# A change to a kernel

A Trainium2 kernel in Tile. Each change is traced through the code before it is run; then its result is given, and at the end why.

## The inputs

From the reference program:

~~~python
D_MODEL = 2048
BATCH = 1
SEQ = 256
DEPTH = 1
MIX_WIDTH = D_MODEL
CHUNK = 128
SGU_HEADS = 8
SGU_WIDTH = MIX_WIDTH // 2
SGU_HEAD_DIM = SGU_WIDTH // SGU_HEADS
RET_HEADS = 8
RET_WIDTH = MIX_WIDTH - SGU_WIDTH
RET_HEAD_DIM = RET_WIDTH // RET_HEADS
IN_WIDTH = 2 * SGU_WIDTH + 4 * RET_WIDTH
D_FF = ((8 * D_MODEL // 3 + 255) // 256) * 256
ROPE_BASE = 10000.0
EPS = 1e-6
kernel_name = "hybrid_sgu_retention_block"
_first_inputs = setup_inputs
_narrow_inputs = setup_inputs
_drawn_inputs = setup_inputs
def setup_inputs(seed: int = 0) -> dict:
    key = jax.random.key(seed)
    ks = jax.random.split(key, 18)
    f = jnp.float32
    n = lambda k, shape, s: jax.random.normal(k, shape, f) * s
    return {
        "x": jax.random.normal(ks[0], (BATCH, SEQ, D_MODEL), f),
        "norm1_g": 1.0 + n(ks[1], (DEPTH, D_MODEL), 0.02),
        "w_in": n(ks[2], (DEPTH, D_MODEL, IN_WIDTH), D_MODEL ** -0.5),
        "sgu_ln_g": 1.0 + n(ks[3], (DEPTH, SGU_HEADS, SGU_HEAD_DIM), 0.02),
        "sgu_ln_b": n(ks[4], (DEPTH, SGU_HEADS, SGU_HEAD_DIM), 0.02),
        "w_spatial": n(ks[5], (DEPTH, SGU_HEADS, CHUNK, CHUNK), CHUNK ** -0.5),
        "b_spatial": 1.0 + n(ks[6], (DEPTH, SGU_HEADS, CHUNK), 0.02),
        "ret_gn_g": 1.0 + n(ks[7], (DEPTH, RET_HEADS, RET_HEAD_DIM), 0.02),
        "ret_gn_b": n(ks[8], (DEPTH, RET_HEADS, RET_HEAD_DIM), 0.02),
        "w_out": n(ks[9], (DEPTH, MIX_WIDTH, D_MODEL), MIX_WIDTH ** -0.5),
        "norm2_g": 1.0 + n(ks[10], (DEPTH, D_MODEL), 0.02),
        "w_gate": n(ks[11], (DEPTH, D_MODEL, D_FF), D_MODEL ** -0.5),
        "w_up": n(ks[12], (DEPTH, D_MODEL, D_FF), D_MODEL ** -0.5),
        "w_down": n(ks[13], (DEPTH, D_FF, D_MODEL), D_FF ** -0.5),
        "final_norm_g": 1.0 + n(ks[14], (D_MODEL,), 0.02),
    }
def setup_inputs(seed=0):
    import zlib
    import numpy as np
    out = dict(_first_inputs(seed))
    spreads = {}
    factors = {'sgu_ln_g': 7.903,
     'sgu_ln_b': 7.821,
     'b_spatial': 5.05,
     'ret_gn_g': 8.0,
     'ret_gn_b': 8.0,
     'norm2_g': 5.061,
     'final_norm_g': 2.783}
    for name, (base, spread) in spreads.items():
        noise = np.random.default_rng([zlib.crc32(name.encode()), seed]).standard_normal(out[name].shape)
        drawn = base * np.exp(spread * noise) if base else spread * noise
        out[name] = __import__('jax').numpy.asarray(drawn.astype(out[name].dtype))
    for name, factor in factors.items():
        out[name] = (out[name] * factor).astype(out[name].dtype)
    return out
def setup_inputs(seed=0):
    out = dict(_narrow_inputs(seed))
    wider = {'sgu_ln_g': 4.13,
     'sgu_ln_b': 4.11,
     'b_spatial': 3.97,
     'ret_gn_g': 4.27,
     'ret_gn_b': 4.52,
     'final_norm_g': 3.13}
    for name, times in wider.items():
        mean = out[name].mean()
        out[name] = (mean + times * (out[name] - mean)).astype(out[name].dtype)
    return out
def setup_inputs(seed=0):
    import zlib
    import numpy as np
    out = dict(_drawn_inputs(seed))
    spreads = {}
    factors = {}
    for name, (base, spread) in spreads.items():
        noise = np.random.default_rng([zlib.crc32(name.encode()), seed]).standard_normal(out[name].shape)
        drawn = base * np.exp(spread * noise) if base else spread * noise
        out[name] = __import__('jax').numpy.asarray(drawn.astype(out[name].dtype))
    for name, factor in factors.items():
        out[name] = (out[name] * factor).astype(out[name].dtype)
    return out
~~~

## The kernel

This version passes the check below.

~~~python
import itertools
from contextlib import ExitStack
import concourse.bass as bass
import concourse.tile as tile
from concourse import mybir
from concourse._compat import with_exitstack
F32 = mybir.dt.float32
F32R = mybir.dt.float32r
I32 = mybir.dt.int32
AF = mybir.ActivationFunctionType
ALU = mybir.AluOpType
PSUM = bass.MemoryType.PSUM
P = 128
S = 256
NT = S // P
D = 2048
KD = D // P
H = 8
SGU = 1024
DFF = 5632
KF = DFF // P
NC = 512
HC = NC // P
NF = DFF // NC
EPS = 1e-6
PAD_BIG = 480
PAD_BASE = 40
SEVEN_GU = (1, 3, 5)
WARM = 10
@with_exitstack
def block_kernel(ctx: ExitStack, tc: tile.TileContext, a: dict, out: bass.AP):
    nc = tc.nc
    big = ctx.enter_context(tc.tile_pool(name="big", bufs=1))
    wp = ctx.enter_context(tc.tile_pool(name="wp", bufs=3))
    base = ctx.enter_context(tc.tile_pool(name="base", bufs=1))
    acc = ctx.enter_context(tc.tile_pool(name="acc", bufs=4, space=PSUM))
    sm = ctx.enter_context(tc.tile_pool(name="sm", bufs=4, space=PSUM))
    def mm(o, l, r, start, stop):
        nc.tensor.matmul(o, lhsT=l, rhs=r, start=start, stop=stop)
    def split(src, cols, step):
        parts = []
        for c in range(0, cols, step):
            hi = wp.tile([P, step], F32R, name="hi", bufs=4, padded_shape=[P, 1024])
            lo = wp.tile([P, step], F32R, name="lo", bufs=4, padded_shape=[P, 1024])
            nc.scalar.copy(hi, src[:, c:c + step])
            nc.vector.tensor_tensor(out=lo, in0=src[:, c:c + step], in1=hi.bitcast(F32), op=ALU.subtract)
            parts.append((hi, lo))
        return parts
    def load_piece(src, step=1024):
        raw = wp.tile([P, 2048], F32, name="raw", bufs=3)
        nc.sync.dma_start(raw, src)
        return split(raw, 2048, step)
    def rsqrt(v, n, pool):
        t = pool.tile([P, n], I32, name="rs_t", bufs=2, padded_shape=[P, 8])
        y = pool.tile([P, n], I32, name="rs_y", bufs=2, padded_shape=[P, 8])
        w = pool.tile([P, n], F32, name="rs_w", bufs=2, padded_shape=[P, 8])
        nc.vector.tensor_single_scalar(t, v.bitcast(I32), 1, op=ALU.logical_shift_right)
        nc.vector.tensor_scalar(out=y, in0=t, scalar1=-1.0, scalar2=float(0x5F3759DF), op0=ALU.mult, op1=ALU.add)
        yf = y.bitcast(F32)
        for i in range(3):
            r = pool.tile([P, n], F32, name="rs_r", bufs=6, padded_shape=[P, 8])
            nc.vector.tensor_tensor(out=w, in0=yf, in1=yf, op=ALU.mult)
            nc.vector.scalar_tensor_tensor(out=w, in0=w, scalar=-0.5, in1=v, op0=ALU.mult, op1=ALU.mult)
            nc.vector.scalar_tensor_tensor(out=r, in0=w, scalar=1.5, in1=yf, op0=ALU.add, op1=ALU.mult)
            yf = r
        return yf
    def row_rstd(parts, pool):
        n = parts.shape[1]
        v = pool.tile([P, 1], F32, name="rs_v", bufs=2)
        nc.vector.tensor_reduce(out=v, in_=parts[:, 0:n - 1], op=ALU.add, axis=mybir.AxisListType.X)
        nc.vector.tensor_scalar(out=v, in0=v, scalar1=1.0 / D, scalar2=EPS, op0=ALU.mult, op1=ALU.add)
        w = pool.tile([P, 1], F32, name="rs_u", bufs=2)
        nc.vector.tensor_scalar(
            out=w, in0=parts[:, n - 1:n], scalar1=1.0 / D, scalar2=v, op0=ALU.mult, op1=ALU.add)
        return rsqrt(w, 1, pool)
    big.tile([P, PAD_BIG], F32, name="pad_big")
    base.tile([P, PAD_BASE], F32, name="pad_base")
    x_sb = [big.tile([P, D], F32, name=f"x{n}") for n in range(NT)]
    hT = [big.tile([P, 4, 2 * S], F32R, name=f"hT{i}") for i in range(4)]
    mT = [big.tile([P, 4, 2 * S], F32R, name=f"mT{i}") for i in range(4)]
    head = base.tile([P, 2 * KD + 2 * S], F32, name="head")
    cols = head[:, 0:2 * KD]
    ident = base.tile([P, P], F32, name="ident")
    ones = base.tile([P, P], F32, name="ones")
    sq1 = base.tile([P, NT, 4], F32, name="sq1")
    sq2 = base.tile([P, NT, 4], F32, name="sq2")
    sq3 = base.tile([P, NT, 4], F32, name="sq3")
    def gemm_tok(lT, pieces, order, todo=(), apart=0):
        ps = [acc.tile([P, NC], F32, name="acc") for _ in range(NT)]
        todo = dict(todo)
        k_first, k_last = 4 * order[0], 4 * order[-1] + 3
        def row_tile(n, ks):
            for k, wh, wl in ks:
                ah = lT[k // 4][:, k % 4, n * P:(n + 1) * P]
                al = lT[k // 4][:, k % 4, S + n * P:S + (n + 1) * P]
                mm(ps[n], ah, wh, k == k_first, False)
                mm(ps[n], ah, wl, False, False)
                mm(ps[n], al, wh, False, k == k_last)
        kept = []
        for i, g in enumerate(order):
            for f in todo.get(i, ()):
                f()
            parts = pieces(g)
            per = 4 // len(parts)
            ks = [
                (4 * g + per * j + q, hi[:, q * NC:(q + 1) * NC], lo[:, q * NC:(q + 1) * NC])
                for j, (hi, lo) in enumerate(parts) for q in range(per)
            ]
            if i < len(order) - apart:
                for k in ks:
                    for n in range(NT):
                        row_tile(n, [k])
            else:
                kept += ks
        if kept:
            for n in range(NT):
                row_tile(n, kept)
        return ps
    p1 = ExitStack()
    mix = p1.enter_context(tc.tile_pool(name="mix", bufs=1))
    nc.vector.memset(ones, 1.0)
    for _ in range(WARM):
        ps = sm.tile([P, NC], F32, name="sm")
        mm(ps[:, 0:P], ones, ones, True, True)
    warm = mix.tile([P, 1], F32, name="warm")
    nc.scalar.activation(warm, ones[:, 0:1], AF.Silu)
    def work():
        return mix.tile([P, NC], F32, name="work", bufs=22)
    def const8():
        return mix.tile([P, H, P], F32, name="const8", bufs=2)
    first = []
    for g in range(4):
        raw = wp.tile([P, 2048], F32, name="raw", bufs=3)
        xt = [work() for _ in range(2)]
        for j in range(2):
            if g == 0 and j == 0:
                nc.sync.dma_start(head, a["head"])
                xt[0] = head[:, 2 * KD:2 * KD + 2 * S]
            else:
                nc.sync.dma_start(xt[j], a["xT"][2 * g + j])
            if g == 0:
                for c in range(2 * j, 2 * j + 2):
                    nc.sync.dma_start(raw[:, c * NC:(c + 1) * NC], a["w_in"][0, g][:, c * NC:(c + 1) * NC])
        if g > 0:
            nc.sync.dma_start(raw, a["w_in"][0, g])
        if g == 0:
            first += split(raw[:, 0:NC], NC, NC)
        for q in range(4):
            k = 4 * g + q
            src = xt[q // 2][:, q % 2 * S:(q % 2 + 1) * S]
            nc.scalar.activation(hT[g][:, q, 0:S], src, AF.Copy, scale=cols[:, k:k + 1])
            nc.vector.scalar_tensor_tensor(
                out=hT[g][:, q, S:2 * S], in0=src, scalar=cols[:, k:k + 1],
                in1=hT[g][:, q, 0:S].bitcast(F32), op0=ALU.mult, op1=ALU.subtract)
            if g == 0 and q < 3:
                first += split(raw[:, (q + 1) * NC:(q + 2) * NC], NC, NC)
        if g > 0:
            first.append(split(raw, 2048, NC if g == 1 else 1024))
    first = [first[0:4]] + first[4:]
    csn = mix.tile([P, NT, 2, 64], F32, name="csn")
    wsT, xi = const8(), const8()
    tril = mix.tile([P, P], F32, name="tril")
    vecs = mix.tile([P, 2 * H], F32, name="vecs")
    bs, zeta = vecs[:, 0:H], vecs[:, H:2 * H]
    gains = {}
    def load_x():
        for n in range(NT):
            nc.sync.dma_start(x_sb[n], a["x"][n * P:(n + 1) * P])
        nc.sync.dma_start(csn, a["csn"])
    def load_gains(i):
        gains[i] = mix.tile([P, 2, SGU], F32, name="gains")
        nc.sync.dma_start(gains[i], a["gains"][2 * i:2 * i + 2].partition_broadcast(P))
    def load_sgu():
        nc.sync.dma_start(wsT, a["wsT"])
        nc.sync.dma_start(tril, a["tril"])
        nc.sync.dma_start(vecs, a["vecs"])
        nc.gpsimd.tensor_tensor(out=wsT, in0=wsT, in1=tril.unsqueeze(1).broadcast_to([P, H, P]), op=ALU.mult)
    def load_xi():
        nc.sync.dma_start(ident, a["ident"])
        nc.sync.dma_start(xi, a["xi"].partition_broadcast(P))
    def load_decay():
        st["decay"] = const8()
        nc.sync.dma_start(st["decay"], a["decay"])
    def sumsq(src, dst):
        junk = wp.tile([P, NC], mybir.dt.bfloat16, name="junk", bufs=1)
        nc.scalar.activation(junk, src, AF.Square, accum_out=dst)
    rstd1, cosr, sinr, nsinr = [], [], [], []
    def stats1():
        for n in range(NT):
            for c in range(4):
                sumsq(x_sb[n][:, c * NC:(c + 1) * NC], sq1[:, n, c:c + 1])
            r = base.tile([P, 1], F32, name=f"rstd1_{n}")
            nc.vector.tensor_copy(r, row_rstd(sq1[:, n, :], base))
            rstd1.append(r)
            for lst, src, f in ((cosr, csn[:, n, 0, :], 1.0), (sinr, csn[:, n, 1, :], 1.0), (nsinr, csn[:, n, 1, :], -1.0)):
                t = mix.tile([P, 64], F32, name=f"rot{len(cosr)}{len(sinr)}{len(nsinr)}")
                nc.vector.tensor_scalar(out=t, in0=src, scalar1=r, scalar2=f, op0=ALU.mult, op1=ALU.mult)
                lst.append(t)
    def w_in_pieces(c):
        if c == 0:
            return lambda g: first[g]
        return lambda g: load_piece(a["w_in"][c, g])
    def heads(t):
        return t.rearrange("p (h d) -> p h d", h=HC)
    def norm_heads(src, dst, gi, half):
        st = mix.tile([P, HC, 6], F32, name="st", bufs=2)
        mv = mix.tile([P, HC, 2], F32, name="mv", bufs=2)
        v = mix.tile([P, HC], F32, name="var", bufs=2)
        for h in range(HC):
            nc.vector.bn_stats(out=st[:, h, :], in_=src[:, h * P:(h + 1) * P])
        for h in range(HC):
            nc.vector.bn_aggr(out=mv[:, h, :], in_=st[:, h, :])
        nc.vector.tensor_scalar(out=v, in0=mv[:, :, 1], scalar1=EPS, scalar2=None, op0=ALU.add)
        r = rsqrt(v, HC, mix)
        for h in range(HC):
            nc.vector.tensor_scalar(
                out=dst[:, h * P:(h + 1) * P], in0=src[:, h * P:(h + 1) * P],
                scalar1=mv[:, h, 0:1], scalar2=r[:, h:h + 1], op0=ALU.subtract, op1=ALU.mult)
        cs = slice(half * NC, (half + 1) * NC)
        nc.gpsimd.tensor_tensor(out=dst, in0=dst, in1=gains[gi][:, 0, cs], op=ALU.mult)
        nc.gpsimd.tensor_tensor(out=dst, in0=dst, in1=gains[gi][:, 1, cs], op=ALU.add)
    st = {}
    def scaled(ps, n):
        t = work()
        nc.scalar.activation(t, ps, AF.Copy, scale=rstd1[n])
        return t
    def evac_vs(half, ps):
        for n in range(NT):
            st["vs", half, n] = scaled(ps[n], n)
    def norm_vs(half):
        for n in range(NT):
            t = st["vs", half, n]
            norm_heads(t, t, 0, half)
    def evac_rot(key, half, ps):
        for n in range(NT):
            t = work()
            u = work()
            shape = [P, HC, 2, 64]
            p4, t4, u4 = (z.rearrange("p (h e d) -> p h e d", h=HC, e=2) for z in (ps[n], t, u))
            nc.vector.tensor_tensor(
                out=t4, in0=p4, in1=cosr[n].unsqueeze(1).unsqueeze(1).broadcast_to(shape), op=ALU.mult)
            half_shape = [P, HC, 64]
            nc.vector.tensor_tensor(
                out=u4[:, :, 0, :], in0=p4[:, :, 1, :], in1=nsinr[n].unsqueeze(1).broadcast_to(half_shape), op=ALU.mult)
            nc.vector.tensor_tensor(
                out=u4[:, :, 1, :], in0=p4[:, :, 0, :], in1=sinr[n].unsqueeze(1).broadcast_to(half_shape), op=ALU.mult)
            nc.gpsimd.tensor_tensor(out=t, in0=t, in1=u, op=ALU.add)
            st[key, half, n] = t
    def evac_vr(half, ps):
        for n in range(NT):
            t = scaled(ps[n], n)
            st["vr", half, n] = t
        z = work()
        nc.gpsimd.tensor_tensor(
            out=heads(z), in0=heads(st["vr", half, 0]),
            in1=zeta[:, half * HC:(half + 1) * HC].unsqueeze(2).broadcast_to([P, HC, P]), op=ALU.mult)
        st["vz", half] = z
    def evac_g(half, ps):
        for n in range(NT):
            t = work()
            nc.scalar.activation(t, ps[n], AF.Silu, scale=rstd1[n])
            nc.vector.tensor_tensor(out=t, in0=t, in1=st["on", half, n], op=ALU.mult)
            st["y", H // HC + half, n] = t
    def evac_u(half, ps):
        for n in range(NT):
            t = work()
            nc.vector.scalar_tensor_tensor(
                out=t, in0=ps[n], scalar=rstd1[n], in1=st["mb", half, n], op0=ALU.mult, op1=ALU.mult)
            st["y", half, n] = t
    def sgu(half):
        for n in range(NT):
            ps = sm.tile([P, NC], F32, name="sm")
            v = st["vs", half, n]
            for h in range(HC):
                mm(ps[:, h * P:(h + 1) * P], wsT[:, half * HC + h, :], v[:, h * P:(h + 1) * P], True, True)
            t = work()
            nc.vector.tensor_tensor(
                out=heads(t), in0=heads(ps),
                in1=bs[:, half * HC:(half + 1) * HC].unsqueeze(2).broadcast_to([P, HC, P]), op=ALU.add)
            st["mb", half, n] = t
    def turn(key, half):
        for n in range(NT):
            ps = sm.tile([P, NC], F32, name="sm")
            src = st[key, half, n]
            for h in range(HC):
                nc.tensor.transpose(ps[:, h * P:(h + 1) * P], src[:, h * P:(h + 1) * P], ident)
            t = work()
            nc.scalar.copy(t, ps)
            st[key + "T", half, n] = t
            if key == "q" and n == 1:
                t = work()
                nc.vector.tensor_tensor(
                    out=heads(t), in0=heads(ps), in1=xi[:, half * HC:(half + 1) * HC, :], op=ALU.mult)
                st["qx", half] = t
    def scores(half):
        for n in range(NT):
            ps = sm.tile([P, NC], F32, name="sm")
            q, k = st["qT", half, n], st["kT", half, n]
            for h in range(HC):
                hs = slice(h * P, (h + 1) * P)
                mm(ps[:, hs], k[:, hs], q[:, hs], True, True)
            t = work()
            nc.vector.tensor_tensor(
                out=heads(t), in0=heads(ps), in1=st["decay"][:, half * HC:(half + 1) * HC, :], op=ALU.mult)
            st["sc", half, n] = t
        ps = sm.tile([P, NC], F32, name="sm")
        for h in range(HC):
            hs = slice(h * P, (h + 1) * P)
            mm(ps[:, hs], st["k", half, 0][:, hs], st["vz", half][:, hs], True, True)
        t = work()
        nc.scalar.copy(t, ps)
        st["kv", half] = t
    def attend(half):
        for n in range(NT):
            ps = sm.tile([P, NC], F32, name="sm")
            for h in range(HC):
                hs = slice(h * P, (h + 1) * P)
                mm(ps[:, hs], st["sc", half, n][:, hs], st["vr", half, n][:, hs], True, n == 0)
                if n == 1:
                    mm(ps[:, hs], st["qx", half][:, hs], st["kv", half][:, hs], False, True)
            t = work()
            norm_heads(ps, t, 1, half)
            st["on", half, n] = t
    def turn_y(quarter):
        for n in range(NT):
            ps = sm.tile([P, NC], F32, name="sm")
            src = st["y", quarter, n]
            for h in range(HC):
                nc.tensor.transpose(ps[:, h * P:(h + 1) * P], src[:, h * P:(h + 1) * P], ident)
            hi = mT[quarter][:, :, n * P:(n + 1) * P]
            lo = mT[quarter][:, :, S + n * P:S + (n + 1) * P]
            nc.scalar.copy(hi, heads(ps))
            nc.vector.tensor_tensor(out=lo, in0=heads(ps), in1=hi.bitcast(F32), op=ALU.subtract)
    plan = [
        (lambda ps: evac_vs(0, ps), {}),
        (lambda ps: evac_vs(1, ps), {2: [load_x], 3: [stats1]}),
        (lambda ps: evac_rot("q", 0, ps), {1: [lambda: load_gains(0), lambda: norm_vs(0)], 2: [load_sgu], 3: [load_xi]}),
        (lambda ps: evac_rot("k", 0, ps), {0: [lambda: norm_vs(1)], 1: [lambda: sgu(0)], 2: [lambda: turn("q", 0)]}),
        (lambda ps: evac_vr(0, ps), {0: [lambda: sgu(1)], 1: [load_decay], 2: [lambda: turn("k", 0)], 3: [lambda: load_gains(1)]}),
        (lambda ps: evac_rot("q", 1, ps), {2: [lambda: scores(0)]}),
        (lambda ps: evac_rot("k", 1, ps), {2: [lambda: attend(0), lambda: turn("q", 1)]}),
        (lambda ps: evac_vr(1, ps), {2: [lambda: turn("k", 1)]}),
        (lambda ps: evac_g(0, ps), {2: [lambda: scores(1)]}),
        (lambda ps: evac_g(1, ps), {2: [lambda: attend(1), lambda: turn_y(2)]}),
        (lambda ps: evac_u(0, ps), {2: [lambda: turn_y(3)]}),
        (lambda ps: evac_u(1, ps), {2: [lambda: turn_y(0)]}),
    ]
    waiting = None
    for i, (evac, todo) in enumerate(plan):
        if i == 1:
            todo[3].append(waiting)
        ps = gemm_tok(hT, w_in_pieces(i), range(4), todo)
        if i == 0:
            waiting = lambda ps=ps, evac=evac: evac(ps)
        else:
            evac(ps)
    h2 = hT
    def residual1(c, n, ps, sq):
        xs = x_sb[n][:, c * NC:(c + 1) * NC]
        nc.vector.tensor_tensor(out=xs, in0=ps, in1=xs, op=ALU.add)
        sumsq(xs, sq[:, n, c:c + 1])
    def residual(c, ps, sq):
        for n in range(NT):
            residual1(c, n, ps[n], sq)
    def sums_of(x11, x12, x21, x22, dst):
        t = ff.tile([P, 4, P], F32, name="sums", bufs=1)
        nc.vector.tensor_tensor(out=t[:, 0, :], in0=x21, in1=x22, op=ALU.add)
        nc.vector.tensor_tensor(out=t[:, 1, :], in0=x21, in1=x11, op=ALU.subtract)
        nc.vector.tensor_tensor(out=t[:, 2, :], in0=t[:, 0, :], in1=x11, op=ALU.subtract)
        nc.vector.tensor_tensor(out=t[:, 3, :], in0=x12, in1=t[:, 2, :], op=ALU.subtract)
        nc.scalar.copy(dst[:, 0, :, :], t)
        nc.vector.tensor_tensor(out=dst[:, 1, :, :], in0=t, in1=dst[:, 0, :, :].bitcast(F32), op=ALU.subtract)
    def turn_x(c):
        for half in range(2):
            ps = sm.tile([P, NC], F32, name="sm")
            for j in range(2):
                k = 4 * c + 2 * half + j
                for n in range(NT):
                    nc.tensor.transpose(
                        ps[:, j * S + n * P:j * S + (n + 1) * P], x_sb[n][:, k * P:(k + 1) * P], ident)
            for j in range(2):
                k = 4 * c + 2 * half + j
                g2 = cols[:, KD + k:KD + k + 1]
                src = ps[:, j * S:(j + 1) * S]
                nc.scalar.activation(h2[c][:, 2 * half + j, 0:S], src, AF.Copy, scale=g2)
                nc.vector.scalar_tensor_tensor(
                    out=h2[c][:, 2 * half + j, S:2 * S], in0=src, scalar=g2,
                    in1=h2[c][:, 2 * half + j, 0:S].bitcast(F32), op0=ALU.mult, op1=ALU.subtract)
            p = 2 * c + half
            if p in SEVEN_GU:
                hf = ff.tile([P, 2, S], F32, name="hf", bufs=1)
                for j in range(2):
                    g2 = cols[:, KD + 2 * p + j:KD + 2 * p + j + 1]
                    nc.scalar.activation(hf[:, j, :], ps[:, j * S:(j + 1) * S], AF.Copy, scale=g2)
                sums_of(hf[:, 0, 0:P], hf[:, 1, 0:P], hf[:, 0, P:], hf[:, 1, P:], h2s[p])
    for c in range(4):
        todo = {3: [lambda: turn_y(1)]} if c == 0 else {2: [lambda: turn_x(c - 1)]}
        ps = gemm_tok(mT, lambda g: load_piece(a["w_out"][c, g]), [2, 3, 0, 1], todo)
        residual(c, ps, sq2)
        if c == 0:
            p1.close()
            ff = ctx.enter_context(tc.tile_pool(name="ff", bufs=1))
            h2s = {p: ff.tile([P, 2, 4, P], F32R, name=f"h2s{p}") for p in SEVEN_GU}
    af = [ff.tile([P, 4, S], F32, name=f"af{j}") for j in range(NF)]
    rstd2 = []
    def pair_classic(src):
        return load_piece(src)
    odd = itertools.count()
    def pair_seven(src):
        raw = wp.tile([P, 2048], F32, name="raw", bufs=3)
        nc.sync.dma_start(raw, src)
        b12, b22, b21 = raw[:, 0:NC], raw[:, 2 * NC:3 * NC], raw[:, 3 * NC:]
        t = big.tile([P, 4 * NC], F32, name=f"mT{next(odd) % 2}")
        t13, t24 = t[:, 0:2 * NC], t[:, 2 * NC:]
        (plain,) = split(raw[:, NC:3 * NC], 2 * NC, 2 * NC)
        nc.vector.tensor_tensor(
            out=t13.rearrange("p (b c) -> p b c", b=2), in0=b12.unsqueeze(1).broadcast_to([P, 2, NC]),
            in1=raw[:, NC:3 * NC].rearrange("p (b c) -> p b c", b=2), op=ALU.subtract)
        nc.vector.tensor_tensor(out=t24[:, 0:NC], in0=b22, in1=t13[:, 0:NC], op=ALU.subtract)
        nc.vector.tensor_tensor(out=t24[:, NC:], in0=b21, in1=t24[:, 0:NC], op=ALU.subtract)
        (one,) = split(t13, 2 * NC, 2 * NC)
        (last,) = split(b21, NC, NC)
        (two,) = split(t24, 2 * NC, 2 * NC)
        cut = lambda part, h: tuple(x[:, h * NC:(h + 1) * NC] for x in part)
        return {1: cut(plain, 0), 3: cut(plain, 1), 5: cut(one, 0), 7: cut(one, 1),
                6: cut(two, 0), 4: cut(two, 1), 2: cut(last, 0)}
    def three(bank, left, right, start, stop):
        (lh, ll), (rh, rl) = left, right
        mm(bank, lh, rh, start, False)
        mm(bank, lh, rl, False, False)
        mm(bank, ll, rh, False, stop)
    odd_quad = itertools.count()
    def quad(src, order, seven, left, forms, todo=(), apart=0):
        todo = dict(todo)
        bank = {k: acc.tile([P, NC], F32, name="acc") for k in ("11", "12", "21", "22")}
        begun, mixed = set(), {}
        last7 = max([i for i, p in enumerate(order) if p in seven], default=-1)
        classic_left = [p for p in order if p not in seven]
        if seven:
            for k in (1, 5, 7, 6):
                bank[k] = sm.tile([P, NC], F32, name="sm")
        where = {1: 1, 2: "11", 3: "12", 4: "21", 5: 5, 6: 6, 7: 7}
        def go(b, l, r, stop):
            three(bank[b], l, r, b not in begun, stop)
            begun.add(b)
        kept = []
        for i, p in enumerate(order):
            for f in todo.get(i, ()):
                f()
            if p in seven:
                right = pair_seven(src(p))
                for k in (1, 3, 5, 7, 2, 6, 4) if i else (1, 5, 7, 6, 3, 2, 4):
                    whole = i == len(order) - 1 if isinstance(where[k], str) else i == last7
                    go(where[k], forms(p, k), right[k], whole)
                if i == last7:
                    t = big.tile([P, 4, NC], F32, name=f"mT{2 + next(odd_quad) % 2}")
                    t1, v, w, z = (t[:, i, :] for i in range(4))
                    nc.scalar.copy(t1, bank[1])
                    nc.vector.tensor_tensor(out=v, in0=bank[6], in1=t1, op=ALU.add)
                    nc.vector.tensor_tensor(out=w, in0=bank[5], in1=v, op=ALU.add)
                    nc.vector.tensor_tensor(out=z, in0=bank[7], in1=w, op=ALU.add)
                    nc.vector.tensor_tensor(out=v, in0=bank[7], in1=v, op=ALU.add)
                    mixed = {"11": t1, "12": w, "21": v, "22": z}
                continue
            (h0, l0), (h1, l1) = pair_classic(src(p))
            cut = lambda h, l, c: (h[:, c * NC:(c + 1) * NC], l[:, c * NC:(c + 1) * NC])
            right = {"12": cut(h0, l0, 0), "11": cut(h0, l0, 1), "22": cut(h1, l1, 0), "21": cut(h1, l1, 1)}
            todo_rows = [(p, right, i == len(order) - 1)]
            if i >= len(order) - apart:
                kept += todo_rows
                if i < len(order) - 1:
                    continue
                todo_rows, kept = kept, []
            for r in "12":
                for p_, right_, end in todo_rows:
                    for m in "12":
                        for c in "12":
                            go(r + c, left(p_, r + m), right_[m + c], end and m == "2")
        return bank, mixed
    def left_of(hi_lo):
        def left(p, rm):
            r, m = int(rm[0]) - 1, int(rm[1]) - 1
            return hi_lo(2 * p + m, r)
        return left
    def h2_at(k, r):
        h = h2[k // 4][:, k % 4, :]
        return h[:, r * P:(r + 1) * P], h[:, S + r * P:S + (r + 1) * P]
    h2_left = left_of(h2_at)
    def h2_forms(p, k):
        if k in (1, 2, 4):
            return h2_left(p, {1: "11", 2: "12", 4: "22"}[k])
        j = {5: 0, 7: 1, 6: 2, 3: 3}[k]
        return h2s[p][:, 0, j, :], h2s[p][:, 1, j, :]
    def finish_up(j, bank, mixed):
        rows = []
        for r in range(NT):
            g, u = bank[f"{r + 1}1"], bank[f"{r + 1}2"]
            if mixed:
                gs, us = mixed[f"{r + 1}1"], mixed[f"{r + 1}2"]
                nc.vector.tensor_tensor(out=gs, in0=g, in1=gs, op=ALU.add)
                nc.vector.tensor_tensor(out=us, in0=u, in1=us, op=ALU.add)
                g, u = gs, us
            sg = ff.tile([P, NC], F32, name="sg", bufs=2)
            t = u if mixed else ff.tile([P, NC], F32, name="ar", bufs=4)
            nc.scalar.activation(sg, g, AF.Silu, scale=rstd2[r])
            nc.vector.scalar_tensor_tensor(out=t, in0=u, scalar=rstd2[r], in1=sg, op0=ALU.mult, op1=ALU.mult)
            rows.append(t)
        return rows
    def turn_a(j, rows):
        for half in range(2):
            ps = sm.tile([P, NC], F32, name="sm")
            for q in range(2):
                f = 2 * half + q
                for n in range(NT):
                    nc.tensor.transpose(ps[:, q * S + n * P:q * S + (n + 1) * P], rows[n][:, f * P:(f + 1) * P], ident)
            nc.scalar.copy(af[j][:, 2 * half:2 * half + 2, :], ps.rearrange("p (q t) -> p q t", q=2))
    def norm2():
        for n in range(NT):
            r = base.tile([P, 1], F32, name=f"rstd2_{n}")
            nc.vector.tensor_copy(r, row_rstd(sq2[:, n, :], base))
            rstd2.append(r)
    waiting = None
    for j in range(NF):
        todo = {}
        if j == 0:
            todo[5] = [lambda: turn_x(3), norm2]
        else:
            todo[6] = [waiting]
        bank, mixed = quad(lambda p: a["w_gu"][j, p], range(KD // 2), SEVEN_GU, h2_left, h2_forms, todo)
        rows = finish_up(j, bank, mixed)
        waiting = lambda j=j, rows=rows: turn_a(j, rows)
    gf = big.tile([P, D], F32, name="hT3")
    nc.gpsimd.dma_start(gf, a["gf"].partition_broadcast(P))
    def a_split():
        made = {}
        def at(k, r):
            j = k // 4
            if j not in made:
                h = big.tile([P, 2, 4, S], F32R, name=f"hT{next(odd) % 3}")
                hi, lo = h[:, 0], h[:, 1]
                nc.scalar.copy(hi, af[j])
                nc.vector.tensor_tensor(out=lo, in0=af[j], in1=hi.bitcast(F32), op=ALU.subtract)
                made[j] = hi, lo
            return tuple(x[:, k % 4, r * P:(r + 1) * P] for x in made[j])
        return left_of(at)
    for c in range(2):
        todo = {6: [waiting]} if c == 0 else {}
        bank, _ = quad(lambda p: a["w_down"][c, p], range(KF // 2), (), a_split(), None, todo, 2 if c else 0)
        for n in range(NT):
            for m in range(2):
                residual1(2 * c + m, n, bank[f"{n + 1}{m + 1}"], sq3)
        if c == 0:
            for m in range(2):
                for n in range(NT):
                    xs = x_sb[n][:, m * NC:(m + 1) * NC]
                    nc.gpsimd.tensor_tensor(out=xs, in0=xs, in1=gf[:, m * NC:(m + 1) * NC], op=ALU.mult)
    for n in range(NT):
        r = row_rstd(sq3[:, n, :], base)
        for c in (0, 2, 1, 3):
            xs = x_sb[n][:, c * NC:(c + 1) * NC]
            if c >= 2:
                nc.vector.scalar_tensor_tensor(
                    out=xs, in0=xs, scalar=r, in1=gf[:, c * NC:(c + 1) * NC], op0=ALU.mult, op1=ALU.mult)
            elif c == 0:
                nc.scalar.activation(xs, xs, AF.Copy, scale=r)
            else:
                nc.scalar.activation(xs, xs, AF.Copy, scale=r)
            nc.sync.dma_start(out[n * P:(n + 1) * P, c * NC:(c + 1) * NC], xs)
_PLAN = [2, 3, 4, 6, 8, 5, 7, 9, 10, 11, 0, 1]
def _chunks(w, order=None):
    k, n = w.shape
    w = w.reshape(k // 512, 4, P, n // NC, NC)
    if order is not None:
        w = w[:, :, :, order]
    return w.transpose(3, 0, 2, 1, 4).reshape(n // NC, k // 512, P, 4 * NC)
def _pairs(w1, w2):
    import numpy as np
    k, n = w1.shape
    w = np.stack([np.asarray(v).reshape(k // 256, 2, P, n // NC, NC) for v in (w2, w1)])
    return w.transpose(4, 1, 3, 2, 0, 5).reshape(n // NC, k // 256, P, 4 * NC)
def _constants():
    import numpy as np
    f = np.float32
    half = P // 2
    e = (np.arange(half, dtype=f) / f(half)).astype(np.float64)
    inv = (f(1) / np.power(10000.0, e).astype(f)).astype(f)
    ang = np.arange(S, dtype=f)[:, None] * inv[None, :]
    csn = np.stack([np.cos(ang), np.sin(ang)], axis=1).astype(f)
    csn = csn.reshape(NT, P, 2, half).transpose(1, 0, 2, 3)
    lg = np.log1p(-np.exp2(-5.0 - np.arange(H)))
    idx = np.arange(P, dtype=np.float64)
    diff = idx[None, :] - idx[:, None]
    scale = P ** -0.5
    decay = np.where(diff[:, None, :] >= 0, np.exp(np.maximum(diff, 0)[:, None, :] * lg[None, :, None]), 0.0) * scale
    zeta = np.exp((P - 1.0 - idx)[:, None] * lg[None, :]) * scale
    xi = np.exp((idx + 1.0)[None, :] * lg[:, None])
    return {
        "csn": csn,
        "decay": decay.astype(f),
        "zeta": zeta.astype(f),
        "xi": xi.astype(f),
        "tril": (diff >= 0).astype(f),
        "ident": np.eye(P, dtype=f),
    }
def kernel(x, norm1_g, w_in, sgu_ln_g, sgu_ln_b, w_spatial, b_spatial, ret_gn_g, ret_gn_b,
           w_out, norm2_g, w_gate, w_up, w_down, final_norm_g):
    import numpy as np
    import concourse.bacc as bacc
    from concourse.bass_utils import run_bass_kernel_spmd
    c = _constants()
    x2 = np.asarray(x)[0]
    xT = x2.T.reshape(KD // 2, 2, P, S).transpose(0, 2, 1, 3).reshape(KD // 2, P, 2 * S)
    def col(v):
        return np.asarray(v).reshape(KD, P).T
    arrays = {
        "x": x2,
        "xT": xT,
        "head": np.concatenate([col(norm1_g[0]), col(norm2_g[0]), xT[0]], axis=1),
        "w_in": _chunks(np.asarray(w_in)[0], _PLAN),
        "w_out": _chunks(np.asarray(w_out)[0]),
        "w_gu": _pairs(np.asarray(w_gate)[0], np.asarray(w_up)[0]),
        "w_down": _pairs(*(np.asarray(w_down)[0].reshape(DFF, 2, 2, NC)[:, :, i].reshape(DFF, D // 2) for i in range(2))),
        "wsT": np.asarray(w_spatial)[0].transpose(2, 0, 1),
        "vecs": np.concatenate([np.asarray(b_spatial)[0].T, c["zeta"]], axis=1),
        "gains": np.stack([np.asarray(v)[0].reshape(SGU) for v in (sgu_ln_g, sgu_ln_b, ret_gn_g, ret_gn_b)]),
        "gf": np.asarray(final_norm_g),
        "csn": c["csn"],
        "decay": c["decay"],
        "xi": c["xi"],
        "tril": c["tril"],
        "ident": c["ident"],
    }
    nc = bacc.Bacc("TRN2", target_bir_lowering=False, num_devices=1)
    feeds, args = {}, {}
    for name, v in arrays.items():
        v = np.ascontiguousarray(v)
        feeds[f"in_{name}"] = v
        args[name] = nc.dram_tensor(f"in_{name}", v.shape, mybir.dt.from_np(v.dtype), kind="ExternalInput").ap()
    out = nc.dram_tensor("out_0", (S, D), F32, kind="ExternalOutput").ap()
    with tile.TileContext(nc) as tc:
        block_kernel(tc, args, out)
    r = run_bass_kernel_spmd(nc, [feeds], core_ids=[0])
    return r.results[0]["out_0"].reshape(1, S, D)
~~~

## The check

Each version is built for the chip and then run in the instruction-level simulator with its race detector on. The run must end, and the outputs must be finite and agree with the reference within bounds. A version can fail by a data race, a semaphore race, a deadlock, NaN or inf, wrong values, a read of memory that it has not written, or a refusal by the build. The simulator fills memory that was never written with NaN and refuses most reads of bytes that still belong to an earlier tile. Tile gives a tile its slot at its first write; tiles of one tag take their slots in the order in which the code first writes them, while other ready work may be reordered; a deadlock over slots is found when the kernel is built.

## Change 1, to the kernel above

~~~diff
--- before.py
+++ after.py
@@ -25,7 +25,8 @@
 EPS = 1e-6
 PAD_BIG = 480
 PAD_BASE = 40
-SEVEN_GU = (1, 3, 5)
+SEVEN_GU = (1, 3, 4, 6)
+SEVEN_DOWN = (2, 6, 10, 14, 18)
 WARM = 10
 @with_exitstack
 def block_kernel(ctx: ExitStack, tc: tile.TileContext, a: dict, out: bass.AP):
@@ -363,11 +364,12 @@
         for n in range(NT):
             residual1(c, n, ps[n], sq)
     def sums_of(x11, x12, x21, x22, dst):
-        t = ff.tile([P, 4, P], F32, name="sums", bufs=1)
-        nc.vector.tensor_tensor(out=t[:, 0, :], in0=x21, in1=x22, op=ALU.add)
-        nc.vector.tensor_tensor(out=t[:, 1, :], in0=x21, in1=x11, op=ALU.subtract)
-        nc.vector.tensor_tensor(out=t[:, 2, :], in0=t[:, 0, :], in1=x11, op=ALU.subtract)
-        nc.vector.tensor_tensor(out=t[:, 3, :], in0=x12, in1=t[:, 2, :], op=ALU.subtract)
+        t = ff.tile([P, 4, P], F32, name="sg", bufs=2)
+        nc.vector.tensor_tensor(out=t[:, 0, :], in0=x22, in1=x21, op=ALU.subtract)
+        nc.vector.tensor_tensor(out=t[:, 1, :], in0=x11, in1=x21, op=ALU.subtract)
+        nc.vector.scalar_tensor_tensor(
+            out=t[:, 2, :], in0=t[:, 0, :], scalar=-1.0, in1=x11, op0=ALU.mult, op1=ALU.subtract)
+        nc.vector.tensor_tensor(out=t[:, 3, :], in0=x12, in1=t[:, 2, :], op=ALU.add)
         nc.scalar.copy(dst[:, 0, :, :], t)
         nc.vector.tensor_tensor(out=dst[:, 1, :, :], in0=t, in1=dst[:, 0, :, :].bitcast(F32), op=ALU.subtract)
     def turn_x(c):
@@ -388,7 +390,7 @@
                     in1=h2[c][:, 2 * half + j, 0:S].bitcast(F32), op0=ALU.mult, op1=ALU.subtract)
             p = 2 * c + half
             if p in SEVEN_GU:
-                hf = ff.tile([P, 2, S], F32, name="hf", bufs=1)
+                hf = ff.tile([P, 2, S], F32, name="sg", bufs=2)
                 for j in range(2):
                     g2 = cols[:, KD + 2 * p + j:KD + 2 * p + j + 1]
                     nc.scalar.activation(hf[:, j, :], ps[:, j * S:(j + 1) * S], AF.Copy, scale=g2)
@@ -406,21 +408,23 @@
     def pair_classic(src):
         return load_piece(src)
     odd = itertools.count()
-    def pair_seven(src):
+    def begin_seven(src):
         raw = wp.tile([P, 2048], F32, name="raw", bufs=3)
         nc.sync.dma_start(raw, src)
-        b12, b22, b21 = raw[:, 0:NC], raw[:, 2 * NC:3 * NC], raw[:, 3 * NC:]
-        t = big.tile([P, 4 * NC], F32, name=f"mT{next(odd) % 2}")
-        t13, t24 = t[:, 0:2 * NC], t[:, 2 * NC:]
+        t = big.tile([P, 4, NC], F32, name=f"mT{next(odd) % 2}")
+        nc.scalar.copy(t[:, 0:2, :], raw[:, NC:3 * NC].rearrange("p (b c) -> p b c", b=2))
+        nc.gpsimd.dma_start(t[:, 0:2, :], src[:, 0:NC].unsqueeze(1).broadcast_to([P, 2, NC]), accum_op=ALU.add)
+        return raw, t
+    def pair_seven(raw, t):
+        t = t.rearrange("p b c -> p (b c)")
+        b22, b21 = raw[:, 2 * NC:3 * NC], raw[:, 3 * NC:]
+        t1, t2, t4 = t[:, 0:NC], t[:, 2 * NC:3 * NC], t[:, 3 * NC:]
         (plain,) = split(raw[:, NC:3 * NC], 2 * NC, 2 * NC)
-        nc.vector.tensor_tensor(
-            out=t13.rearrange("p (b c) -> p b c", b=2), in0=b12.unsqueeze(1).broadcast_to([P, 2, NC]),
-            in1=raw[:, NC:3 * NC].rearrange("p (b c) -> p b c", b=2), op=ALU.subtract)
-        nc.vector.tensor_tensor(out=t24[:, 0:NC], in0=b22, in1=t13[:, 0:NC], op=ALU.subtract)
-        nc.vector.tensor_tensor(out=t24[:, NC:], in0=b21, in1=t24[:, 0:NC], op=ALU.subtract)
-        (one,) = split(t13, 2 * NC, 2 * NC)
         (last,) = split(b21, NC, NC)
-        (two,) = split(t24, 2 * NC, 2 * NC)
+        nc.vector.tensor_tensor(out=t2, in0=b22, in1=t1, op=ALU.add)
+        nc.vector.tensor_tensor(out=t4, in0=b21, in1=t2, op=ALU.add)
+        (one,) = split(t[:, 0:2 * NC], 2 * NC, 2 * NC)
+        (two,) = split(t[:, 2 * NC:], 2 * NC, 2 * NC)
         cut = lambda part, h: tuple(x[:, h * NC:(h + 1) * NC] for x in part)
         return {1: cut(plain, 0), 3: cut(plain, 1), 5: cut(one, 0), 7: cut(one, 1),
                 6: cut(two, 0), 4: cut(two, 1), 2: cut(last, 0)}
@@ -435,7 +439,6 @@
         bank = {k: acc.tile([P, NC], F32, name="acc") for k in ("11", "12", "21", "22")}
         begun, mixed = set(), {}
         last7 = max([i for i, p in enumerate(order) if p in seven], default=-1)
-        classic_left = [p for p in order if p not in seven]
         if seven:
             for k in (1, 5, 7, 6):
                 bank[k] = sm.tile([P, NC], F32, name="sm")
@@ -443,13 +446,15 @@
         def go(b, l, r, stop):
             three(bank[b], l, r, b not in begun, stop)
             begun.add(b)
-        kept = []
+        kept, ahead = [], {}
         for i, p in enumerate(order):
+            if i + 1 < len(order) and order[i + 1] in seven:
+                ahead[order[i + 1]] = begin_seven(src(order[i + 1]))
             for f in todo.get(i, ()):
                 f()
             if p in seven:
-                right = pair_seven(src(p))
-                for k in (1, 3, 5, 7, 2, 6, 4) if i else (1, 5, 7, 6, 3, 2, 4):
+                right = pair_seven(*ahead.pop(p))
+                for k in (1, 3, 2, 5, 7, 6, 4):
                     whole = i == len(order) - 1 if isinstance(where[k], str) else i == last7
                     go(where[k], forms(p, k), right[k], whole)
                 if i == last7:
@@ -498,7 +503,7 @@
             if mixed:
                 gs, us = mixed[f"{r + 1}1"], mixed[f"{r + 1}2"]
                 nc.vector.tensor_tensor(out=gs, in0=g, in1=gs, op=ALU.add)
-                nc.vector.tensor_tensor(out=us, in0=u, in1=us, op=ALU.add)
+                nc.vector.tensor_tensor(out=us, in0=u, in1=us, op=ALU.subtract)
                 g, u = gs, us
             sg = ff.tile([P, NC], F32, name="sg", bufs=2)
             t = u if mixed else ff.tile([P, NC], F32, name="ar", bufs=4)
@@ -523,10 +528,10 @@
     for j in range(NF):
         todo = {}
         if j == 0:
-            todo[5] = [lambda: turn_x(3), norm2]
+            todo[2] = [lambda: turn_x(3), norm2]
         else:
-            todo[6] = [waiting]
-        bank, mixed = quad(lambda p: a["w_gu"][j, p], range(KD // 2), SEVEN_GU, h2_left, h2_forms, todo)
+            todo[7] = [waiting]
+        bank, mixed = quad(lambda p: a["w_gu"][j, p], range(KD // 2), SEVEN_GU[0 if j else 1:], h2_left, h2_forms, todo)
         rows = finish_up(j, bank, mixed)
         waiting = lambda j=j, rows=rows: turn_a(j, rows)
     gf = big.tile([P, D], F32, name="hT3")
@@ -543,9 +548,29 @@
                 made[j] = hi, lo
             return tuple(x[:, k % 4, r * P:(r + 1) * P] for x in made[j])
         return left_of(at)
+    def a_forms(left):
+        made = {}
+        def forms(p, k):
+            if k in (1, 2, 4):
+                return left(p, {1: "11", 2: "12", 4: "22"}[k])
+            if p not in made:
+                made[p] = ff.tile([P, 2, 4, P], F32R, name=f"h2s{SEVEN_GU[len(made) % len(SEVEN_GU)]}")
+                q = 2 * p % 4
+                x0, x1 = af[p // 2][:, q, :], af[p // 2][:, q + 1, :]
+                sums_of(x0[:, 0:P], x1[:, 0:P], x0[:, P:], x1[:, P:], made[p])
+            j = {5: 0, 7: 1, 6: 2, 3: 3}[k]
+            return made[p][:, 0, j, :], made[p][:, 1, j, :]
+        return forms
     for c in range(2):
-        todo = {6: [waiting]} if c == 0 else {}
-        bank, _ = quad(lambda p: a["w_down"][c, p], range(KF // 2), (), a_split(), None, todo, 2 if c else 0)
+        todo = {7: [waiting]} if c == 0 else {}
+        left = a_split()
+        bank, mixed = quad(
+            lambda p: a["w_down"][c, p], range(KF // 2), SEVEN_DOWN, left, a_forms(left), todo, 2 if c else 0)
+        for n in range(NT):
+            for m in range(2):
+                xs = x_sb[n][:, (2 * c + m) * NC:(2 * c + m + 1) * NC]
+                nc.vector.tensor_tensor(
+                    out=xs, in0=xs, in1=mixed[f"{n + 1}{m + 1}"], op=ALU.subtract if m else ALU.add)
         for n in range(NT):
             for m in range(2):
                 residual1(2 * c + m, n, bank[f"{n + 1}{m + 1}"], sq3)
~~~

### Trace

1. The diff, in order.
   - Constants: `SEVEN_GU` becomes (1, 3, 4, 6); `SEVEN_DOWN` = (2, 6, 10, 14, 18) is new.
   - `sums_of`: four left sums get new signs; its tile moves from tag `sums` to `sg` (bufs 2).
   - `turn_x`: `hf` moves from its own tag to `sg`.
   - `pair_seven` is divided: `begin_seven` loads `raw`, copies two blocks into an `mT0`/`mT1` tile and adds b12 by an accumulating gpsimd DMA; `pair_seven` forms t2 and t4 and splits.
   - `quad`: begins a seven pair one trip early through `ahead`; product order is (1, 3, 2, 5, 7, 6, 4).
   - `finish_up`: column 2 subtracts `mixed`.
   - GU loop: `turn_x(3)` and `norm2` at trip 2, `turn_a` at trip 7, j = 0 uses (3, 4, 6).
   - Down loop: seven pairs, `a_forms` on `h2s` tags, `mixed` applied to `x_sb`, `waiting` at trip 7.

2. Does the new algebra still give A·B? `_pairs` lays raw out as b12, b11, b22, b21. The copy plus the DMA give t1 = b11+b12 and t3 = b22+b12; then t2 = b22+t1 and t4 = b21+t2. The left sums are s5 = a22−a21, s7 = a11−a21, s6 = a21−a22−a11 and s3 = a12+s6. Let T = b11+b12+b22.
   - C21 = P1+P6+P7+P4. The a11 terms are b11−T+b22+b12 = 0; a21 gives T−b22−b12 = b11; a22 gives −T+b21+T = b21.
   - C12 = P3−(P1+P6+P5). a11 gives −b22−b11+T = b12; a12 gives b22; a21 gives b22−T+b11+b12 = 0; a22 gives −b22+T−b11−b12 = 0.
   - C22 = −(P1+P5+P6+P7). a11 gives −b11+T−b22−b12 = 0; a21 gives b12; a22 gives b22.
   - C11 = P1+P2.
   
   Every sign agrees with `op=ALU.subtract` for `us`, and with `ALU.subtract if m else ALU.add` in the down loop.

3. Are the indices of the down forms right? For p = 2, `q = 2 * p % 4` is 0 and `af[1][:, 0:2]` holds k = 4, 5, the same k that `left` takes from `made[1]`. For p = 18, `af[9]` holds k = 36, 37. The columns 0:P and P: are rows r = 1 and 2. `m` selects chunk 2c+m, matching the host's `[:, :, i]` split. The values are consistent.

4. Is the accumulating DMA legal and ordered? `nc.gpsimd.dma_start(t[:, 0:2, :], ..., accum_op=ALU.add)` goes DRAM to SBUF, F32 to F32. The Trainium skill's DMA page puts per-element accumulate on SWDGE only, and this one is issued from gpsimd. It also warns that a destination may name each element only once while a source may repeat: the destination is [P, 2, 512] dense, and the step of 0 is in the source. Another access during the read-modify-write would lose data, so the neighbours matter. The preceding writer is `nc.scalar.copy(t[:, 0:2, :], ...)` on the same tile and the following readers are `t2` and `split`; Tile draws both dependencies by tile access, with the completion semaphore. No other DMA touches those bytes.

5. Can two begun pairs collide on `mT`? At j = 0, begins for 3, 4, 6 use odd = 0, 1, 2: mT0, mT1, mT0. At trip 3 pair 4 begins (mT1) before pair 3 is consumed from mT0. For j = 1 odd = 3..6: pairs 1, 3, 4, 6 get mT1, mT0, mT1, mT0, so 3 and 4 always differ. Each later quad adds four, keeping that parity. After GU odd = 43. In down `a_split` also takes numbers, but at most one seven pair is outstanding, so a repeated name only waits for an earlier pair. Repeated `hT` names likewise wait for matmuls of earlier pairs only; with `apart` 2 the kept pairs 20 and 21 share j = 10.

6. Do `raw`, `hi` and `lo` cycle? At trip 2 raw(3) is written before raw(2): two of three slots. At trip 3 raw(4) is written beside raw(3). At down trip 17 raw(18) precedes raw(17). `pair_seven` writes four `hi` tiles (plain, last, one, two) into four slots, and products are issued as 1, 3, 2, 5, 7, 6, 4, so the earlier pair's tiles free without needing this pair. No cycle.

7. Do the four sm banks block other sm users? Banks 1, 5, 7, 6 are held from the first seven pair through `last7`. At j = 0 `turn_x(3)` runs at trip 2, before pair 3 first writes them, so pair 6 finds hT[3] and `h2s6` ready. For j ≥ 1 `turn_a` is at trip 7, after `last7` = 6 has mixed.
   
   Down c = 0 is different: the banks fill at trip 2, `waiting` (turn_a(10)) comes at trip 7, and the banks stay held until trip 18. Its transposes therefore lack a slot for twelve trips. Does pair 18, or any pair before it, need af[10]? Pair 18 reads k = 36, 37, which is af[9]; af[10] serves k = 40..43, pairs 20 and 21. So the matmuls to trip 18 are ready work that may pass the stalled transposes, the mix frees four slots, then turn_a(10) runs and pairs 20 and 21 follow.

8. Does anything held by the delayed turn_a(10) stop pair 18? Its rows lie in quad 10's mixed tile, `mT2` (odd_quad 10). Down c = 0 mixes into `mT3` (11), whose former rows turn_a(9) read at j = 10 trip 7. Down c = 1 takes `mT2` much later. `sg` slots are not held by it. The wait is therefore not circular.

9. Tag sharing of `sg`: `hf` and the sums tile are both 512 floats, as is `sg`. `hf` takes one slot, the sums tile the second, and `hf` is released once the sums are formed. Successive uses alternate. In down, `sums_of` needs one slot. For `h2s`, `a_forms` retakes tags 1, 3, 4, 6, 1 with the same [P, 2, 4, P] shape; each previous reader is an earlier pair.

10. Space: one more `h2s` adds 2·4·128·4 = 4096 bytes; dropping `sums` (2048) and `hf` (2048) returns 4096. The net growth is zero.

11. Are the matmul flags intact? `begun` starts each bank by its own first product whatever the order. Banks 1, 5, 7, 6 stop at `last7`; the four acc banks end at trip 7 or 21, both classic. Bank "22" is started by classic pair 0. No order[0] is a seven pair, so `ahead.pop(p)` always finds its entry.

12. Does the gpsimd queue lock up? The `gf` DMA waits for hT3, released by the last GU matmuls, whose accumulates precede it in the code; the down accumulates follow it. The order is one way.

13. Forecast: the riskiest new access is the down pass's sm wait of steps 7 and 8, closed by af[10] being first needed at pair 20, after `last7` = 18. Next is the accumulating DMA, closed by the tile dependencies on `t`. The identities balance and no fault is left standing, so a pass is expected.

Verdict before the run: it passes the check (chance of passing: 86 in 100).

### Result

The version passed the check. It also gave the right result on a Trainium2 chip.

## Why change 1 passed

A near version deadlocked:

~~~text
DeadlockException: Deadlock detected!
Tile hT3_7090 (needed by I-7091, InstDMACopy from kernel.py::538) is waiting for a slot of tag 'hT3' (without tag= or offset=, a tile's tag is its name) of pool 'big' (bufs=1); all of that tag's slots are held by hT3_77.
Tile sm_3411 (needed by I-3412, InstMatmult from kernel.py::381) is waiting for a slot of tag 'sm' (without tag= or offset=, a tile's tag is its name) of pool 'sm' (bufs=4); all of that tag's slots are held by sm_3202, sm_3203, sm_3204, sm_3205.
[cut]
~~~

From that version to this one:

~~~diff
--- before.py
+++ after.py
@@ -529,8 +529,8 @@
         todo = {}
         if j == 0:
-            todo[5] = [lambda: turn_x(3), norm2]
+            todo[2] = [lambda: turn_x(3), norm2]
         else:
             todo[7] = [waiting]
-        bank, mixed = quad(lambda p: a["w_gu"][j, p], range(KD // 2), SEVEN_GU, h2_left, h2_forms, todo)
+        bank, mixed = quad(lambda p: a["w_gu"][j, p], range(KD // 2), SEVEN_GU[0 if j else 1:], h2_left, h2_forms, todo)
         rows = finish_up(j, bank, mixed)
         waiting = lambda j=j, rows=rows: turn_a(j, rows)
~~~

The place that could break is quad j = 0, where the four `sm` slots go to `bank[k] = sm.tile(...)` for products 1, 5, 7, 6 and stay held until the mix at `last7` = 6.

In the near version pair 1 is a seven pair at j = 0, so the banks are first written at trip 1, and `turn_x(3)` comes at trip 5. Its transposes into `ps` need an `sm` slot, and the message shows sm_3411 waiting for one while sm_3202 to sm_3205 hold all four. Those slots return only after pair 6's products. Pair 6 needs `h2[3]` and `h2s[6]`, since k = 12, 13 and p = 6 belong to c = 3, and only `turn_x(3)` writes them. That is a cycle. The hT3_7090 line, the `gf` tile waiting for the old `hT3`, follows from it.

Here `SEVEN_GU[0 if j else 1:]` makes pair 1 classic at j = 0, and `todo[2]` puts `turn_x(3)` before pair 3's first product. Tiles of one tag get slots in first-write order, so the transposes are served first. That rule is stated under "The check"; the message shows only the wait for a slot.

In the down pass `turn_a(10)` waits from trip 7, but af[10] is first needed at pair 20, after pair 18 frees the banks.

The trace in hindsight. Step 7 decided it: `turn_x(3)` at trip 2, before pair 3 first writes the four banks, so pair 6 finds hT[3] and `h2s6`. Its down-pass count also holds: trips 7 to 18 are twelve, pair 18 reads af[9], pairs 20 and 21 read af[10].

Step 5's counts hold as well: quad j = 0 takes three numbers and each of the ten later quads takes four, so 3 + 10·4 = 43 are used after GU. 

The result settles the doubts of steps 4 and 7, the accumulating DMA and the long `sm` wait; the chip run agreed too.

To carry over. When accumulators hold every slot of a PSUM tag across a loop, check that any other user of that tag whose result an accumulating product needs before they free the slots is first written before them.
